# A change to a kernel

A Trainium2 kernel in Tile. Each change is traced through the code before it is run; then its result is given, and at the end why.

## The inputs

From the reference program:

~~~python
D_MODEL = 2048
BATCH = 1
SEQ = 256
DEPTH = 1
N_META = 16
BLOCK_Q = 128
D_MIX = D_MODEL
D_ATTN = D_MIX // 2
D_CONV = D_MIX - D_ATTN
ATTN_HEAD_DIM = 128
N_ATTN_HEADS = D_ATTN // ATTN_HEAD_DIM
CONV_GROUP_DIM = 128
N_CONV_GROUPS = D_CONV // CONV_GROUP_DIM
GROUP_DIM = 128
N_GROUPS = D_MIX // GROUP_DIM
CONV_WIDTH = 3
D_FF = -(-8 * D_MODEL // (3 * 256)) * 256
D_IN = 3 * D_ATTN + 3 * D_CONV + N_ATTN_HEADS
EPS = 1e-6
NEG = -1e30
GRID_W = 64
CTX_LEN = 256
MLA_HEADS = 8
MLA_NOPE = 128
MLA_ROPE = 64
MLA_V = 128
MLA_Q_RANK = 512
MLA_KV_RANK = 512
MLA_SCALE = (MLA_NOPE + MLA_ROPE) ** -0.5
ROPE_BASE = 10000.0
NA_HEADS = 4
NA_HEAD_DIM = 128
NA_KH = 8
NA_KW = 16
NA_SCALE = NA_HEAD_DIM ** -0.5
FN_GROUPS = 4
FN_CH = 128
MLA_WIDTH = MLA_HEADS * MLA_V
NA_WIDTH = NA_HEADS * NA_HEAD_DIM
FN_WIDTH = FN_GROUPS * FN_CH
MIX_WIDTH = MLA_WIDTH + NA_WIDTH + FN_WIDTH
IN_SPLITS = (MLA_Q_RANK, MLA_KV_RANK, MLA_ROPE, NA_WIDTH, NA_WIDTH, NA_WIDTH, FN_WIDTH)
def setup_inputs(seed=0):
    out = dict(first_inputs(seed))
    for name, value in second_inputs(seed + 1).items():
        if name != "x":
            out[name + "_2"] = value
    return out
def setup_inputs(seed=0):
    import zlib
    import numpy as np
    out = dict(_drawn_inputs(seed))
    spreads = {}
    factors = {'out_gain': 3.505,
     'norm_ffn': 4.808,
     'final_norm': 2.731,
     'g_attn_2': 8.0,
     'g_ffn_2': 4.315,
     'g_q_2': 8.0,
     'g_kv_2': 8.0,
     'na_rpb_2': 8.0,
     'conv_b_2': 4.97,
     'g_final_2': 2.781}
    for name, (base, spread) in spreads.items():
        noise = np.random.default_rng([zlib.crc32(name.encode()), seed]).standard_normal(out[name].shape)
        drawn = base * np.exp(spread * noise) if base else spread * noise
        out[name] = __import__('jax').numpy.asarray(drawn.astype(out[name].dtype))
    for name, factor in factors.items():
        out[name] = (out[name] * factor).astype(out[name].dtype)
    return out
~~~

## The kernel

This version passes the check below. Parts that the changes do not touch are left out, as marked.

~~~python
from contextlib import ExitStack
import numpy as np
import concourse.bacc as bacc
import concourse.bass as bass
import concourse.tile as tile
from concourse import mybir
from concourse.bass_utils import run_bass_kernel_spmd
F32 = mybir.dt.float32
F32R = mybir.dt.float32r
AF = mybir.ActivationFunctionType
ALU = mybir.AluOpType
AX = mybir.AxisListType
P = 128
D = 2048
KT = 16
S = 256
NM = 16
TX = S + NM
# ... lines 19 to 21 left out
NAS = 128 ** -0.5
MLAS = 192 ** -0.5
THIRDS = [(0, 16), (16, 30), (30, 44)]
LN_EXP = "natural_log_exp_and_others"
U = 8
BUFS = {
    "m0": 1, "m1": 1, "m2": 1, "m3": 1, "m4": 1, "m5": 1, "n4": 3, "s2a": 2, "s2b": 2, "s1a": 2, "s1b": 2,
    "s1c": 2, "gr": 2, "gv": 1, "gt": 1, "kr": 1, "nm": 2, "ll": 2, "mx": 2, "ca": 1, "cb": 1, "cc": 1,
}
PHASES = {"w1": 130, "w2": 264, "w3": 122, "w4": 264}
COLS = {}
def _cols():
    o = 0
    for name, n in (
        ("norm_mix", 16), ("out_gain", 16), ("norm_ffn", 16), ("final_norm", 16), ("g_attn", 16),
        ("g_ffn", 16), ("g_final", 16), ("g_q", 4), ("g_kv", 4), ("conv_w", 24), ("conv_w_2", 264),
        ("conv_b_2", 88), ("b_mod", 96), ("b_f", 1),
    ):
        COLS[name] = o
# ... lines 41 to 52 stand in the diff
        self.w_pool = ctx.enter_context(tc.tile_pool(name="wsplit", bufs=self.BUFS))
        self.hook = hook
        self.order = {n: [] for n in PHASES}
        self.pos = 0
        self.loaded = 0
        self.prepped = 0
        self.raw = {}
        self.units = {}
    def load(self, n):
        while self.loaded < min(n, len(self.drams)):
            name, c = self.drams[self.loaded]
            t = self.raw_pool.tile([P, U, P], F32, tag="raw", name="raw")
            self.nc.sync.dma_start(out=t, in_=self.dr[name][c])
            self.raw[self.loaded] = t
            self.loaded += 1
    def prep(self, u):
        while self.prepped <= min(u, len(self.drams) - 1):
            v = self.prepped
            self.load(v + 1)
            src = self.raw.pop(v)
# ... lines 73 to 79 stand in the diff
            self.prepped += 1
            self.hook()
    def take(self, key, look=None):
# ... lines 83 to 86 left out
        wh, wl = self.units[u]
        return wh, wl, i
    def pad(self):
        while self.pos % U:
            self.order[self.drams[self.pos // U][0]].append(None)
# ... lines 92 to 98 stand in the diff
    pp = ctx.enter_context(tc.tile_pool(name="pp", bufs=3, space=bass.MemoryType.PSUM))
    ps2 = ctx.enter_context(tc.tile_pool(name="ps2", bufs=2, space=bass.MemoryType.PSUM))
    ps1 = ctx.enter_context(tc.tile_pool(name="ps1", bufs=1, space=bass.MemoryType.PSUM))
    tasks = []
    def tick():
        for g in list(tasks):
            try:
# ... lines 106 to 111 stand in the diff
    def pj():
        return pp.tile([P, 512], F32, tag="pj", name="pj")
# ... lines 114 to 186 stand in the diff
        o = COLS[name] + i
        return cols[:, o:o + n]
# ... lines 189 to 194 stand in the diff
            tl, i = self.t[k]
            return tl[:, i, 0, a:b]
        def l(self, k, a=None, b=None):
            tl, i = self.t[k]
            return tl[:, i, 1, a:b]
    def slots_a(n):
        return Act([
            (big.tile([P, 8, 2, n], F32R, tag="A1", name="A1"), 8),
            (big.tile([P, 4, 2, n], F32R, tag="A2a", name="A2a"), 4),
            (big.tile([P, 4, 2, n], F32R, tag="A2b", name="A2b"), 4),
        ])
    def slots_b(n):
        return Act([
            (big.tile([P, 8, 2, n], F32R, tag="B1", name="B1"), 8),
            (big.tile([P, 8, 2, n], F32R, tag="B2", name="B2"), 8),
        ])
    def split_from(act, k, src):
# ... lines 212 to 219 stand in the diff
    def proj(keys, act, ks, a, b, mid=None):
        pss = [pj() for _ in keys]
# ... lines 222 to 229 stand in the diff
        for k in range(nk):
            if taken is None:
                tk = [ws.take((w, k, c0 + c)) for c in range(4)]
            else:
                tk = taken[k]
            wh, wl, i = tk[0]
            assert i % 4 == 0
            for t, ps in zip(toks, pss):
                xh, xl = act.h(k, P * t, P * t + P), act.l(k, P * t, P * t + P)
# ... lines 239 to 242 left out
    def po(shape=(P, 512)):
        return ps1.tile(list(shape), F32, tag="po", name="po")
    def rsqrt(v, out):
        t = st([P, v.shape[-1]], "gt")
        A.activation(out, v, AF.Ln)
        A.activation(out, out, AF.Exp, scale=-0.5)
        A.activation(t, out, AF.Square)
        V.scalar_tensor_tensor(out=t, in0=t, scalar=-0.5, in1=v, op0=ALU.mult, op1=ALU.mult)
        V.scalar_tensor_tensor(out=out, in0=t, scalar=1.5, in1=out, op0=ALU.add, op1=ALU.mult)
    def rstd_of(ps, n, out):
        v = st([P, out.shape[-1]], "gv")
        V.tensor_scalar(v, ps, 1.0 / n, EPS, op0=ALU.mult, op1=ALU.add)
# ... lines 255 to 260 stand in the diff
        A.activation(h, resid[:, k, :], AF.Copy, scale=g)
# ... lines 262 to 299 stand in the diff
        z, t, s = (ft[:, i, :] for i in range(3))
# ... lines 301 to 309 stand in the diff
        V.tensor_tensor(s, s, t, op=ALU.mult)
        V.tensor_tensor(w, s, s, op=ALU.mult)
# ... lines 312 to 317 stand in the diff
            out=csum[0][:, 256:], in0=q, scalar=-2.0, in1=z, op0=ALU.mult, op1=ALU.add
        )
        step, cur = 1, 0
        while step < TX:
            a, b = csum[cur], csum[1 - cur]
# ... lines 323 to 338 stand in the diff
            ps = ps2.tile([P, 512], F32, tag="S", name="S")
            T.matmul(ps[:, :n], lhsT=q[:, P * i:P * i + P], rhs=k[:, :n], start=True, stop=False)
            T.matmul(ps[:, :n], lhsT=sel[:, P * h:P * h + P], rhs=cs[:, 256:256 + n], start=False, stop=True)
            sc.append(ps)
# ... lines 343 to 347 left out
        prob = []
        nm = st([P, 2], "nm")
# ... lines 350 to 358 left out
        for i, n in ((0, 144), (1, TX)):
            A.activation(
                prob[i], prob[i], AF.Exp, bias=nm[:, i:i + 1], scale=-1.0, accum_out=l[:, i:i + 1]
            )
        V.reciprocal(l, l)
# ... lines 364 to 369 stand in the diff
        T.transpose(t0[:, 128:256], prob[1][:, 16:144], ident)
        T.transpose(t0[:, 256:384], prob[1][:, 144:272], ident)
        T.transpose(t1[0:16, 0:128], prob[0][:, 0:16], ident)
        T.transpose(t1[0:16, 128:256], prob[1][:, 0:16], ident)
# ... lines 374 to 378 left out
        ps = po()
# ... lines 380 to 383 left out
        sq = st([P, S], "s1c")
# ... lines 385 to 389 left out
        V.scalar_tensor_tensor(out=q, in0=ps[:, :S], scalar=NAS, in1=rstd[:, NM:], op0=ALU.mult, op1=ALU.mult)
# ... lines 391 to 395 left out
    def first_group():
        pss = [pj() for _ in range(3)]
        keys = [("w_in_f", 0), ("w_in", 0), ("w_in", 8)]
        rng = [(0, TX), (NM, TX), (0, TX)]
# ... lines 400 to 504 stand in the diff
                V.tensor_tensor(acc2, acc2, sq, op=ALU.add)
    ctx_state = {}
    def mod_finish_a():
        for t, n in ((modx, 96), (modc, 32)):
# ... lines 509 to 514 left out
    def mod_finish_b():
        V.tensor_tensor(modx[:, 0, 32:96], modx[:, 0, 32:96], modx[:, 1, 32:96], op=ALU.add)
        V.tensor_tensor(modx[:, 0, 32:96], modx[:, 0, 32:96], col("b_mod", 32, 64), op=ALU.add)
        V.scalar_tensor_tensor(
# ... lines 519 to 535 stand in the diff
        for g in range(4):
            t = st([P, 4, S], "n4") if g else ca
            G.dma_start(out=t, in_=d["ctxT"][:, 4 * g:4 * g + 4, :])
            A.activation(t, t, AF.Square)
# ... lines 540 to 545 left out
        ps = po()
        T.matmul(ps[:, :S], lhsT=ones, rhs=ca[:, 0, :], start=True, stop=True)
        rc = st([P, S], "gr")
        rstd_of(ps[:, :S], D, rc)
        yield
        ch = slots_b(S)
        ctx_state["h"] = ch
# ... lines 553 to 595 stand in the diff
        r2 = st([P, S], "gr")
# ... lines 597 to 602 stand in the diff
        rstd_of(t, D, r2)
        yield
        for g in range(4):
            for i in range(4):
                k = 4 * g + i
                V.scalar_tensor_tensor(
# ... lines 609 to 615 stand in the diff
    kr = st([P, 512], "kr")
    ckvc = st([P, 4, S], "m4")
    def kn(h):
# ... lines 619 to 621 left out
    ch = ctx_state["h"]
    dftl = st([P, 2, 2, S], "ca")
    G.dma_start(out=dftl, in_=d["dftl"])
    cb = st([P, 4, S], "cb")
    rope, wfn = cb[:, 0:2, :], cb[:, 2:4, :].rearrange("p a (b c) -> p (a b) c", c=P)
    G.dma_start(out=rope, in_=d["rope"])
    G.dma_start(out=wfn, in_=d["w_fnet"])
    cc = st([P, 3 * P], "cc")
    perm, dftc = cc[:, 0:P], cc[:, P:]
# ... lines 631 to 669 stand in the diff
    def y2_split(tl, i, src):
        h = tl[:, i, 0, :]
        A.copy(h, src)
        V.tensor_tensor(tl[:, i, 1, :], src, h.bitcast(F32), op=ALU.subtract)
    def softmax_tail(prob, l):
# ... lines 675 to 681 stand in the diff
            for t in range(2):
                for qi in range(2):
                    kt = 2 * half + t
                    T.transpose(
                        tp[:, 256 * t + P * qi:256 * t + P * qi + P], prob[qi][:, P * kt:P * kt + P], ident
                    )
            pt = st([P, 512], "s2b")
            if half == 0:
                A.copy(pt, tp)
# ... lines 691 to 697 stand in the diff
                ps[:, :S], lhsT=vsl(kt), rhs=pts[kt // 2][:, 256 * (kt % 2):256 * (kt % 2) + 256],
                start=kt == 0, stop=kt == 3,
            )
        y2_split(tl, i, ps[:, :S])
# ... lines 702 to 707 stand in the diff
        prob = []
        for qi in range(2):
            ps = ps2.tile([P, 512], F32, tag="S", name="S")
            T.matmul(ps, lhsT=qn[:, h, P * qi:P * qi + P], rhs=kn(h), start=True, stop=True)
            p = pr[:, qi, :]
            V.tensor_tensor_reduce(p, ps, p, -1.0, -NEG * 10, ALU.add, ALU.min, nm[:, qi:qi + 1])
            A.activation(p, p, AF.Exp, bias=nm[:, qi:qi + 1], scale=-1.0, accum_out=l[:, qi:qi + 1])
# ... lines 715 to 730 stand in the diff
                T.matmul(
                    ps[:, :S], lhsT=xc[:, t, cs_, :], rhs=dftl[:, t, cs_, :], start=n == 0, stop=n == 3
# ... lines 733 to 741 stand in the diff
        for g in gens:
            yield from g
            yield
    for c in range(4):
        ps = proj([("qn", c)], xh, ALLK, 0, S)[0]
        A.activation(qn[:, c, :], ps[:, :S], AF.Copy, scale=NAS)
    for c in range(4):
        ps = proj([("kn", c)], xh, ALLK, 0, S)[0]
# ... lines 750 to 778 stand in the diff
        t = st([P, S], "s1c")
# ... lines 780 to 791 stand in the diff
        if g == 0:
            t0 = big.tile([P, 4, 512], F32, tag="A2b", name="vm0")
            vm[g] = [t0[:, t, :] for t in range(4)]
        else:
            t2 = [st([P, 2, 512], "m%d" % i) for i in (2, 3)]
            vm[g] = [t2[t // 2][:, t % 2, :] for t in range(4)]
        for pair in range(2):
            pss = proj_nat("uv", ckvn, 4, (2 * pair, 2 * pair + 1), 4 * g, taken=tk)
            for i, ps in enumerate(pss):
                if i == 0:
# ... lines 802 to 809 stand in the diff
        mx = st([P, 2], "mx")
        nm = st([P, 2], "nm")
        l = st([P, 2], "ll")
        prob = []
        for qi in range(2):
            ps = ps2.tile([P, 512], F32, tag="S", name="S")
            T.matmul(ps, lhsT=q[:, P * qi:P * qi + P], rhs=k, start=True, stop=False)
            T.matmul(ps, lhsT=qr[e:e + 64, P * qi:P * qi + P], rhs=kr[e:e + 64, :], start=False, stop=True)
            V.tensor_reduce(mx[:, qi:qi + 1], ps, axis=AX.X, op=ALU.max)
            V.tensor_scalar(nm[:, qi:qi + 1], mx[:, qi:qi + 1], -MLAS, None, op0=ALU.mult)
            p = pr[:, qi, :]
            A.activation(p, ps, AF.Exp, bias=nm[:, qi:qi + 1], scale=MLAS, accum_out=l[:, qi:qi + 1])
            prob.append(p)
# ... lines 823 to 875 stand in the diff
        w = [col("conv_w_2", 88 * j + c) for j in range(3)]
        A.activation(y, ps[:, :S], AF.Identity, scale=w[1], bias=col("conv_b_2", c))
        V.scalar_tensor_tensor(
            out=y[:, 1:], in0=ps[:, 0:S - 1], scalar=w[0], in1=y[:, 1:], op0=ALU.mult, op1=ALU.add
# ... lines 880 to 884 left out
    first = True
    for ti, (f0, f1) in enumerate(THIRDS):
# ... lines 887 to 889 left out
        while i < len(lst):
            n = 3 if first else 1
            first = False
            keys = [("w_up2", c) for c in lst[i:i + n]]
            pss = proj(keys, hf2, ALLK, 0, S)
# ... lines 895 to 903 left out
        last = ti == 2
        for j in range(KT):
# ... lines 906 to 908 left out
            V.scalar_tensor_tensor(
                out=xr[:, j, :], in0=ps[:, :S], scalar=modx[:, 0, 80 + j:81 + j], in1=xr[:, j, :],
                op0=ALU.mult, op1=ALU.add,
            )
# ... lines 913 to 919 stand in the diff
    T.matmul(ps[:, :S], lhsT=ones, rhs=acc[:, :S], start=True, stop=True)
    r = st([P, S], "gr")
    rstd_of(ps[:, :S], D, r)
# ... lines 923 to 946 left out
def _constants():
# ... lines 948 to 954 left out
    sel = np.zeros((8, 8, P), np.float32)
    for h in range(8):
        sel[h, h] = -1.0
# ... lines 958 to 981 left out
def _na_bias(rpb):
# ... lines 983 to 987 left out
    rc = np.where(inside, w[None, :] - w[:, None] + 15, 0)
# ... lines 989 to 996 left out
):
# ... lines 998 to 1000 left out
    cols = np.zeros((P, NCOLS), np.float32)
# ... lines 1002 to 1015 left out
    for nm, a in (("c_bc", c_2), ("cc_bc", c_ctx_2)):
# ... lines 1017 to 1046 left out
~~~

## The check

Each version is built for the chip and then run in the instruction-level simulator with its race detector on. The run must end, and the outputs must be finite and agree with the reference within bounds. A version can fail by a data race, a semaphore race, a deadlock, NaN or inf, wrong values, a read of memory that it has not written, or a refusal by the build. The simulator fills memory that was never written with NaN and refuses most reads of bytes that still belong to an earlier tile. Tile gives a tile its slot at its first write; tiles of one tag take their slots in the order in which the code first writes them, while other ready work may be reordered; a deadlock over slots is found when the kernel is built.

## Change 1, to the kernel above

~~~diff
--- before.py
+++ after.py
@@ -41,12 +41,40 @@
         o += n
     return o
 NCOLS = _cols()
+class Meter:
+    def __init__(self, engine, cost):
+        self.engine, self.cost, self.t = engine, cost, 0.0
+    def __getattr__(self, name):
+        f = getattr(self.engine, name)
+        def call(*args, **kw):
+            self.t += self.cost(name, args, kw)
+            return f(*args, **kw)
+        return call
+def _free(ap):
+    n = 1
+    for x in ap.shape[1:]:
+        n *= x
+    return n
+def _dve_cost(name, args, kw):
+    out = args[0] if args else kw["out"]
+    if name == "memset":
+        return 0.0
+    n = _free(args[1]) if name == "tensor_reduce" else _free(out)
+    return 65 + n / (1.92 if name == "tensor_scalar" else 0.96)
+def _pe_cost(name, args, kw):
+    rhs = kw.get("rhs", args[1] if len(args) > 1 else None)
+    n = _free(rhs)
+    if name == "transpose":
+        return 110.0
+    if rhs.dtype == F32R:
+        return 213.0 if n < 256 else 2 + n / 2.4
+    return 8 + 4 * n / 2.4
 class Stream:
     RAW = 4
     BUFS = 4
     LOOK = 3
-    def __init__(self, nc, ctx, tc, drams, hook):
-        self.nc = nc
+    def __init__(self, nc, vector, ctx, tc, drams, hook):
+        self.nc, self.vector = nc, vector
         self.drams = [(n, c) for n, cnt in PHASES.items() for c in range(cnt)]
         self.dr = drams
         self.raw_pool = ctx.enter_context(tc.tile_pool(name="wraw", bufs=self.RAW))
@@ -73,7 +101,7 @@
             wh = self.w_pool.tile([P, U, P], F32R, tag="wh", name="wh")
             wl = self.w_pool.tile([P, U, P], F32R, tag="wl", name="wl")
             self.nc.scalar.copy(wh, src)
-            self.nc.vector.tensor_tensor(wl, src, wh.bitcast(F32), op=ALU.subtract)
+            self.vector.tensor_tensor(wl, src, wh.bitcast(F32), op=ALU.subtract)
             self.units[v] = (wh, wl)
             self.units.pop(v - self.BUFS, None)
             self.load(v + 1 + self.RAW)
@@ -92,7 +120,7 @@
             self.pos += 1
 def body(tc, d, ctx):
     nc = tc.nc
-    V, A, T, G = nc.vector, nc.scalar, nc.tensor, nc.gpsimd
+    V, A, T, G = Meter(nc.vector, _dve_cost), nc.scalar, Meter(nc.tensor, _pe_cost), nc.gpsimd
     const = ctx.enter_context(tc.tile_pool(name="const", bufs=1))
     big = ctx.enter_context(tc.tile_pool(name="big", bufs=1))
     scr = ctx.enter_context(tc.tile_pool(name="scr", bufs=1))
@@ -106,6 +134,12 @@
                 next(g)
             except StopIteration:
                 tasks.remove(g)
+    def go(g):
+        if next(g, tasks) is not tasks:
+            tasks.append(g)
+    def drain_until(act, k):
+        while k not in act.done:
+            tick()
     def drain():
         while tasks:
             tick()
@@ -114,73 +148,80 @@
     def st(shape, tag, dt=F32):
         return scr.tile(shape, dt, tag=tag, name=tag, bufs=BUFS[tag])
     MODW = 1024
-    mod = {"credit": 0.0, "rate": 0.0, "i": 0, "ld": 0}
+    mod = {"i": 0, "ld": 0, "on": False, "ln": True}
     mod_list = [("A", kh, ct) for kh in range(2) for ct in range(32)]
     mod_list += [("B", kh, ct) for kh in range(2) for ct in range(32, 96)]
     mod_raw = {}
     mod_bc = {}
     modx = const.tile([P, 2, 96], F32, name="modx")
     modc = const.tile([P, 2, 32], F32, name="modc")
-    def mod_load():
-        while mod["ld"] < min(mod["i"] + 3, len(mod_list)):
-            _, kh, ct = mod_list[mod["ld"]]
-            t = st([P, MODW], "m%d" % (mod["ld"] % 3))
-            G.dma_start(out=t, in_=d["w_mod"][kh, ct])
-            mod_raw[mod["ld"]] = t
-            mod["ld"] += 1
-    def mod_steps():
-        i = mod["i"]
-        if i >= len(mod_list):
-            return
-        sec, kh, ct = mod_list[i]
+    def mod_load_one():
+        sec, kh, ct = mod_list[mod["ld"]]
         if (sec, kh) not in mod_bc:
             mod_bc.clear()
             t = st([P, MODW], "m3")
             G.dma_start(out=t, in_=d["c_bc"][kh])
-            A.activation(t, t, AF.Silu)
             tt = None
             if sec == "A":
                 tt = st([P, MODW], "m4")
                 G.dma_start(out=tt, in_=d["cc_bc"][kh])
-                A.activation(tt, tt, AF.Silu)
             mod_bc[sec, kh] = (t, tt)
-            if mod["ln"]:
-                A.preload_act_table_set(LN_EXP)
-        mod_load()
-        t, tt = mod_bc[sec, kh]
-        raw = mod_raw.pop(i)
-        if sec == "A":
-            junk = st([P, MODW], "m5", mybir.dt.bfloat16)
-            V.tensor_tensor_reduce(junk, raw, tt, 1.0, 0.0, ALU.mult, ALU.add, modc[:, kh, ct:ct + 1])
-            yield
-        V.tensor_tensor_reduce(raw, raw, t, 1.0, 0.0, ALU.mult, ALU.add, modx[:, kh, ct:ct + 1])
-        mod["i"] += 1
-        mod_load()
-        yield
+        t = st([P, MODW], "m%d" % (mod["ld"] % 3))
+        G.dma_start(out=t, in_=d["w_mod"][kh, ct])
+        mod_raw[mod["ld"]] = t
+        mod["ld"] += 1
+    def mod_load():
+        i = mod["i"]
+        while mod["ld"] < min(i + 3, len(mod_list)) and mod_list[mod["ld"]][:2] == mod_list[i][:2]:
+            mod_load_one()
     def mod_gen():
         while mod["i"] < len(mod_list):
-            yield from mod_steps()
-    mod["ln"] = True
+            i = mod["i"]
+            sec, kh, ct = mod_list[i]
+            mod_load()
+            t, tt = mod_bc[sec, kh]
+            if i == 0 or mod_list[i - 1][:2] != (sec, kh):
+                yield
+                yield
+                A.activation(t, t, AF.Silu)
+                if tt is not None:
+                    A.activation(tt, tt, AF.Silu)
+                if mod["ln"]:
+                    A.preload_act_table_set(LN_EXP)
+                yield
+            raw = mod_raw.pop(i)
+            if sec == "A":
+                junk = st([P, MODW], "m5", mybir.dt.bfloat16)
+                V.tensor_tensor_reduce(junk, raw, tt, 1.0, 0.0, ALU.mult, ALU.add, modc[:, kh, ct:ct + 1])
+                yield
+            V.tensor_tensor_reduce(raw, raw, t, 1.0, 0.0, ALU.mult, ALU.add, modx[:, kh, ct:ct + 1])
+            mod["i"] += 1
+            if mod["i"] < len(mod_list):
+                mod_load()
+            yield
     mod["gen"] = mod_gen()
     def mod_one():
         next(mod["gen"], None)
     def hook():
-        mod["credit"] += mod["rate"]
-        while mod["credit"] >= 1.0:
-            mod["credit"] -= 1.0
-            mod_one()
-    ws = Stream(nc, ctx, tc, d, hook)
+        tick()
+        V.t = max(V.t, T.t - 3000)
+        if mod["on"] and mod["i"] < len(mod_list):
+            while V.t + 1000 < T.t and mod["i"] < len(mod_list):
+                t = V.t
+                mod_one()
+                if V.t == t:
+                    break
+    ws = Stream(nc, V, ctx, tc, d, hook)
     cols = const.tile([P, NCOLS], F32, name="cols")
-    A.dma_start(out=cols, in_=d["cols"])
+    A.preload_act_table_set(LN_EXP)
+    nc.sync.dma_start(out=cols, in_=d["cols"])
     resid = const.tile([P, KT, TX], F32, name="resid")
     xr = resid[:, :, NM:TX]
     for g in range(4):
-        A.dma_start(out=resid[:, 4 * g:4 * g + 4, :], in_=d["xT"][:, 4 * g:4 * g + 4, :])
-        if g == 0:
-            ws.load(1)
-    ws.load(ws.RAW)
+        nc.sync.dma_start(out=resid[:, 4 * g:4 * g + 4, :], in_=d["xT"][:, 4 * g:4 * g + 4, :])
+        ws.load(g + 1)
     ident = const.tile([P, P], F32, name="ident")
-    A.dma_start(out=ident, in_=d["ident"])
+    nc.sync.dma_start(out=ident, in_=d["ident"])
     ones = const.tile([P, P], F32, name="ones")
     V.memset(ones, 1.0)
     def col(name, i, n=1):
@@ -189,6 +230,7 @@
     class Act:
         def __init__(self, parts):
             self.t = []
+            self.done = set()
             for tl, n in parts:
                 self.t += [(tl, i) for i in range(n)]
         def h(self, k, a=None, b=None):
@@ -212,8 +254,10 @@
         h = act.h(k)
         A.copy(h, src)
         V.tensor_tensor(act.l(k), src, h.bitcast(F32), op=ALU.subtract)
+        act.done.add(k)
     def mm3(out, tk, act, k, a, b, start, stop):
         wh, wl, i = tk
+        assert k in act.done
         T.matmul(out, lhsT=wh[:, i, :], rhs=act.h(k, a, b), start=start, stop=False)
         T.matmul(out, lhsT=wh[:, i, :], rhs=act.l(k, a, b), start=False, stop=False)
         T.matmul(out, lhsT=wl[:, i, :], rhs=act.h(k, a, b), start=False, stop=stop)
@@ -222,8 +266,8 @@
         for n, k in enumerate(ks):
             for (w, c), ps in zip(keys, pss):
                 mm3(ps[:, :b - a], ws.take((w, k, c)), act, k, a, b, n == 0, n == len(ks) - 1)
-            if mid is not None and n == mid[0]:
-                mid[1]()
+            if mid is not None:
+                mid(n)
         return pss
     def proj_nat(w, act, nk, toks, c0, look=None, taken=None):
         pss = [pj() for _ in toks]
@@ -255,6 +299,7 @@
         rsqrt(v, out)
     h1 = slots_b(TX)
     acc = const.tile([P, 512], F32, name="acc")
+    accs = st([P, TX], "s2b")
     def x_prep(k):
         g = col("norm_mix", k)
         h = h1.h(k)
@@ -262,38 +307,43 @@
         V.scalar_tensor_tensor(
             out=h1.l(k), in0=resid[:, k, :], scalar=g, in1=h.bitcast(F32), op0=ALU.mult, op1=ALU.subtract
         )
+        h1.done.add(k)
+        x = resid[:, k, :]
         if k == 0:
-            G.tensor_tensor(acc[:, :TX], resid[:, k, :], resid[:, k, :], op=ALU.mult)
+            G.tensor_tensor(acc[:, :TX], x, x, op=ALU.mult)
+        elif k < 10:
+            sq = st([P, TX], "s1c")
+            G.tensor_tensor(sq, x, x, op=ALU.mult)
+            G.tensor_tensor(acc[:, :TX], acc[:, :TX], sq, op=ALU.add)
+        elif k == 10:
+            A.activation(accs, x, AF.Square)
         else:
-            sq = st([P, TX], "s1c")
-            G.tensor_tensor(sq, resid[:, k, :], resid[:, k, :], op=ALU.mult)
-            G.tensor_tensor(acc[:, :TX], acc[:, :TX], sq, op=ALU.add)
+            sq = st([P, TX], "s1b")
+            A.activation(sq, x, AF.Square)
+            V.tensor_tensor(accs, accs, sq, op=ALU.add)
     rstds = st([P, 2, TX], "kr")
     rstd, rstd_sq = rstds[:, 0, :], rstds[:, 1, :]
     def x_stat():
         ps = po()
-        T.matmul(ps[:, :TX], lhsT=ones, rhs=acc[:, :TX], start=True, stop=True)
+        T.matmul(ps[:, :TX], lhsT=ones, rhs=accs, start=True, stop=False)
+        T.matmul(ps[:, :TX], lhsT=ones, rhs=acc[:, :TX], start=False, stop=True)
         rstd_of(ps[:, :TX], D, rstd)
         A.activation(rstd_sq, rstd, AF.Square)
-    A.preload_act_table_set(LN_EXP)
     for k in range(KT):
         x_prep(k)
-        if k == 1:
-            ws.prep(0)
-        if k == 4:
-            ws.prep(1)
-        if k == 8:
-            ws.prep(2)
+        if k in (0, 2, 5):
+            ws.prep(ws.prepped)
     masks = st([P, 144 + TX], "cc")
-    A.dma_start(out=masks, in_=d["masks"])
+    nc.sync.dma_start(out=masks, in_=d["masks"])
     mask0, mask1 = masks[:, 0:144], masks[:, 144:]
     sel = st([8, 8 * P], "ca")
-    A.dma_start(out=sel, in_=d["sel"])
+    nc.sync.dma_start(out=sel, in_=d["sel"])
     csums = st([8, 2, 256 + TX], "cb")
     csum = [csums[:, 0, :], csums[:, 1, :]]
     V.memset(csums[:, :, 0:256], 0.0)
     y1 = slots_a(S)
     ALLK = list(range(KT))
+    cs_box = {}
     def f_evac(ps):
         ft = st([8, 3, TX], "n4")
         fw = st([8, 2, TX], "n4")
@@ -301,9 +351,11 @@
         w, q = fw[:, 0, :], fw[:, 1, :]
         V.tensor_tensor(z, ps[0:8, :TX], rstd[0:8, :], op=ALU.mult)
         V.tensor_scalar(z, z, col("b_f", 0)[0:8], None, op0=ALU.add)
+        yield
         A.activation(t, z, AF.Abs)
         A.activation(t, t, AF.Tanh, scale=0.5)
         A.preload_act_table_set(LN_EXP)
+        yield
         V.tensor_scalar(s, t, 3.0, None, op0=ALU.add)
         V.reciprocal(s, s)
         V.tensor_scalar(t, t, -1.0, 1.0, op0=ALU.mult, op1=ALU.add)
@@ -312,6 +364,7 @@
         V.tensor_scalar(q, w, 1.0 / 17.0, None, op0=ALU.mult)
         for i in range(7, 0, -1):
             V.scalar_tensor_tensor(out=q, in0=q, scalar=1.0 / (2 * i + 1), in1=w, op0=ALU.add, op1=ALU.mult)
+        yield
         V.scalar_tensor_tensor(out=q, in0=q, scalar=1.0, in1=s, op0=ALU.add, op1=ALU.mult)
         V.tensor_scalar(z, z, 0.0, None, op0=ALU.min)
         V.scalar_tensor_tensor(
@@ -323,16 +376,24 @@
             V.tensor_tensor(b[:, 256:], a[:, 256:], a[:, 256 - step:256 + TX - step], op=ALU.add)
             step *= 2
             cur = 1 - cur
-        return csum[cur]
+            if step == 16:
+                yield
+        cs_box["t"] = csum[cur]
     def gnorm(z, sq, j):
+        yield
         yield
         ps = po()
         T.matmul(ps[:, :S], lhsT=ones, rhs=sq, start=True, stop=True)
         r = st([P, S], "gr")
         rstd_of(ps[:, :S], P, r)
+        yield
         V.scalar_tensor_tensor(out=z, in0=z, scalar=col("out_gain", j), in1=r, op0=ALU.mult, op1=ALU.mult)
         split_from(y1, j, z)
-    def attn1(h, q, hd, cs):
+    def attn1(h, q, hd):
+        while "t" not in cs_box:
+            yield
+        yield
+        cs = cs_box["t"]
         k, vt = hd[:, 0:TX], hd[:, TX:2 * TX]
         sc = []
         for i, n in ((0, 144), (1, TX)):
@@ -364,6 +425,7 @@
         for i, n in ((0, 144), (1, TX)):
             V.tensor_scalar(prob[i], prob[i], l[:, i:i + 1], None, op0=ALU.mult)
         yield
+        yield
         t0 = ps2.tile([P, 512], F32, tag="T", name="T0")
         t1 = ps2.tile([P, 512], F32, tag="T", name="T1")
         T.transpose(t0[:, 0:128], prob[0][:, 16:144], ident)
@@ -400,105 +462,116 @@
         for k in ALLK:
             for (w, c), (a, b), ps in zip(keys, rng, pss):
                 mm3(ps[:, :b - a], ws.take((w, k, c)), h1, k, a, b, k == 0, k == KT - 1)
-            if k == 14:
+            if k == 13:
                 x_stat()
         return pss
-    mod["rate"] = 0.5
     pf, pq, pk = first_group()
     q = q_evac(pq)
-    cs = f_evac(pf)
     hd = head_tile()
     kv_evac(pk, hd[:, 0:TX])
+    go(f_evac(pf))
+    mod["on"] = True
     for h in range(8):
         if h > 0:
             q = q_evac(proj([("w_in", h)], h1, ALLK, NM, TX)[0])
-            tick()
             hd = head_tile()
             kv_evac(proj([("w_in", 8 + h)], h1, ALLK, 0, TX)[0], hd[:, 0:TX])
-            tick()
         kv_evac(proj([("w_in", 16 + h)], h1, ALLK, 0, TX)[0], hd[:, TX:2 * TX])
-        tasks.append(attn1(h, q, hd, cs))
-        tick()
-    def conv1(j):
+        go(attn1(h, q, hd))
+    def conv_mix(ps, gc, u, y, box, j):
+        V.tensor_tensor(u, ps[:, :258], gc, op=ALU.mult)
+        V.tensor_tensor(u, u, rstd_sq[:, 14:TX], op=ALU.mult)
+        yield
+        A.activation(y, u[:, 2:258], AF.Copy, scale=col("conv_w", 16 + j))
+        yield
+        V.scalar_tensor_tensor(out=y, in0=u[:, 1:257], scalar=col("conv_w", 8 + j), in1=y, op0=ALU.mult, op1=ALU.add)
+        V.scalar_tensor_tensor(out=y, in0=u[:, 0:256], scalar=col("conv_w", j), in1=y, op0=ALU.mult, op1=ALU.add)
+        V.tensor_tensor(y, y, rstd[:, NM:], op=ALU.mult)
+        box.append(y)
+    def conv_out(ps, box, j):
+        while not box:
+            yield
+        y = box[0]
+        z = st([P, S], "s1b")
+        sq = st([P, S], "s1c")
+        V.tensor_tensor(z, ps[:, :S], y, op=ALU.mult)
+        yield
+        A.activation(sq, z, AF.Square)
+        yield from gnorm(z, sq, 8 + j)
+    for j in range(8):
         ps = proj([("w_in", 32 + j)], h1, ALLK, 14, TX)[0]
         cv = st([P, 3, TX], "n4")
         gc, u, y = cv[:, 0, :258], cv[:, 1, :258], cv[:, 2, :S]
         A.copy(gc, ps[:, :258])
-        tick()
-        ps = proj([("w_in", 40 + j)], h1, ALLK, 14, TX)[0]
-        V.tensor_tensor(u, ps[:, :258], gc, op=ALU.mult)
-        V.tensor_tensor(u, u, rstd_sq[:, 14:TX], op=ALU.mult)
-        A.activation(y, u[:, 2:258], AF.Copy, scale=col("conv_w", 16 + j))
-        V.scalar_tensor_tensor(out=y, in0=u[:, 1:257], scalar=col("conv_w", 8 + j), in1=y, op0=ALU.mult, op1=ALU.add)
-        V.scalar_tensor_tensor(out=y, in0=u[:, 0:256], scalar=col("conv_w", j), in1=y, op0=ALU.mult, op1=ALU.add)
-        V.tensor_tensor(y, y, rstd[:, NM:], op=ALU.mult)
-        tick()
-        ps = proj([("w_in", 24 + j)], h1, ALLK, NM, TX)[0]
-        z = st([P, S], "s1b")
-        sq = st([P, S], "s1c")
-        V.tensor_tensor(z, ps[:, :S], y, op=ALU.mult)
-        A.activation(sq, z, AF.Square)
-        tasks.append(gnorm(z, sq, 8 + j))
-        next(tasks[-1])
-    for j in range(8):
-        conv1(j)
-        if j < 7:
-            tick()
+        box = []
+        go(conv_mix(proj([("w_in", 40 + j)], h1, ALLK, 14, TX)[0], gc, u, y, box, j))
+        go(conv_out(proj([("w_in", 24 + j)], h1, ALLK, NM, TX)[0], box, j))
     ws.pad()
     hf = slots_b(S)
-    def res_stat(j, first):
-        sq = st([P, S], "s1c")
-        A.activation(sq, xr[:, j, :], AF.Square)
+    def acc_add(sq, first):
         if first:
             V.tensor_copy(acc[:, :S], sq)
         else:
             V.tensor_tensor(acc[:, :S], acc[:, :S], sq, op=ALU.add)
     def out1_evac(ps, j):
         V.tensor_tensor(xr[:, j, :], xr[:, j, :], ps[:, :S], op=ALU.add)
+        yield
         g = col("norm_ffn", j)
         h = hf.h(j)
+        sq = st([P, S], "s1c")
         A.activation(h, xr[:, j, :], AF.Copy, scale=g)
+        A.activation(sq, xr[:, j, :], AF.Square)
+        yield
         V.scalar_tensor_tensor(
             out=hf.l(j), in0=xr[:, j, :], scalar=g, in1=h.bitcast(F32), op0=ALU.mult, op1=ALU.subtract
         )
-        res_stat(j, j == 0)
-    mod["rate"] = 1.0
+        hf.done.add(j)
+        acc_add(sq, j == 0)
     def groups_first(n, first):
         yield list(range(first))
         for j in range(first, n):
             yield [j]
-    def last_gnorm():
-        drain()
     for js in groups_first(KT, 3):
-        mid = (4, last_gnorm) if len(js) > 1 else None
+        mid = (lambda n: drain() if n == 14 else None) if len(js) > 1 else None
         pss = proj([("w_out", j) for j in js], y1, ALLK, 0, S, mid)
         for j, ps in zip(js, pss):
-            out1_evac(ps, j)
+            go(out1_evac(ps, j))
     ws.pad()
     rf = st([P, S], "kr")
     def ffn1_stat():
         ps = po()
         T.matmul(ps[:, :S], lhsT=ones, rhs=acc[:, :S], start=True, stop=True)
         rstd_of(ps[:, :S], D, rf)
-    def g_evac(ps):
-        t = st([P, S], "s1b")
+    def g_evac(ps, g):
+        t = g["t"] = st([P, S], "s1b")
         V.tensor_tensor(t, ps[:, :S], rf, op=ALU.mult)
+        yield
         A.activation(t, t, AF.Silu)
+        yield
         V.tensor_tensor(t, t, rf, op=ALU.mult)
-        return t
+        g["done"] = True
     def u_evac(ps, g, act, i):
+        while "done" not in g:
+            yield
+        g = g["t"]
         V.tensor_tensor(g, ps[:, :S], g, op=ALU.mult)
-        split_from(act, i, g)
-    mod["rate"] = 0.72
+        yield
+        h = act.h(i)
+        A.copy(h, g)
+        yield
+        V.tensor_tensor(act.l(i), g, h.bitcast(F32), op=ALU.subtract)
+        act.done.add(i)
     mod["ln"] = False
     act = slots_a(S)
     acc2 = acc
     def down1_evac(ps, j, last):
         V.tensor_tensor(xr[:, j, :], xr[:, j, :], ps[:, :S], op=ALU.add)
         if last:
+            yield
             sq = st([P, 512], "s2a")
             A.activation(sq[:, 0:S], xr[:, j, :], AF.Square)
             A.activation(sq[:, S:], xr[:, j, :], AF.Square, scale=col("final_norm", j))
+            yield
             if j == 0:
                 V.tensor_copy(acc2, sq)
             else:
@@ -519,17 +592,23 @@
             out=modx[:, 1, 64:80], in0=modx[:, 0, 64:80], scalar=1.0, in1=col("g_ffn", 0, 16),
             op0=ALU.add, op1=ALU.mult,
         )
-    def norm_group(src, r, gt, go, sht, sho, dst, g):
+    def norm_group(src, r, gt, go_, sht, sho, dst, g):
         t = st([P, 4, S], "n4")
         rb = r.unsqueeze(1).to_broadcast([P, 4, S])
         V.tensor_tensor(t, src, rb, op=ALU.mult)
+        yield
         for i in range(4):
             k = 4 * g + i
             A.activation(
                 t[:, i, :], t[:, i, :], AF.Identity,
-                scale=gt[:, go + k:go + k + 1], bias=sht[:, sho + k:sho + k + 1],
+                scale=gt[:, go_ + k:go_ + k + 1], bias=sht[:, sho + k:sho + k + 1],
             )
-            split_from(dst, k, t[:, i, :])
+            A.copy(dst.h(k), t[:, i, :])
+        yield
+        for i in range(4):
+            k = 4 * g + i
+            V.tensor_tensor(dst.l(k), t[:, i, :], dst.h(k).bitcast(F32), op=ALU.subtract)
+            dst.done.add(k)
     def ctx_prep():
         mod_finish_a()
         ca = st([P, 4, S], "n4")
@@ -553,43 +632,46 @@
         for g in range(4):
             t = st([P, 4, S], "n4")
             G.dma_start(out=t, in_=d["ctxT"][:, 4 * g:4 * g + 4, :])
-            norm_group(t, rc, modc[:, 1, :], 0, modc[:, 0, :], 0, ch, g)
-            yield
+            yield
+            yield from norm_group(t, rc, modc[:, 1, :], 0, modc[:, 0, :], 0, ch, g)
     first = True
     for ti, (f0, f1) in enumerate(THIRDS):
+        act.done.clear()
         lst = [(w, f) for f in range(f0, f1) for w in ("w_gate", "w_up")]
         g = None
         i = 0
         while i < len(lst):
             n = 3 if first else 1
-            mid = (8, ffn1_stat) if first else None
+            mid = (lambda n: ffn1_stat() if n == 8 else None) if first else None
             first = False
             keys = lst[i:i + n]
             pss = proj(keys, hf, ALLK, 0, S, mid)
             for (w, f), ps in zip(keys, pss):
                 if w == "w_gate":
-                    g = g_evac(ps)
+                    g = {}
+                    go(g_evac(ps, g))
                 else:
-                    u_evac(ps, g, act, f - f0)
+                    go(u_evac(ps, g, act, f - f0))
             i += n
-            tick()
         last = ti == 2
         if last:
             while mod["i"] < len(mod_list):
                 mod_one()
             A.preload_act_table_set(LN_EXP)
-            tasks.append(ctx_prep())
+            go(ctx_prep())
         for j in range(KT):
             ps = pj()
             for k in range(f0, f1):
+                if k == f1 - 1 and j == 0:
+                    drain_until(act, k - f0)
                 mm3(ps[:, :S], ws.take(("w_down", k, j)), act, k - f0, 0, S, k == f0, k == f1 - 1)
-            down1_evac(ps, j, last)
-            tick()
-    drain()
+            go(down1_evac(ps, j, last))
     ws.pad()
     mod_finish_b()
     xh = slots_a(S)
     def x2_norm():
+        for _ in range(4):
+            yield
         ps = po()
         T.matmul(ps, lhsT=ones, rhs=acc2, start=True, stop=True)
         r1 = st([P, S], "gr")
@@ -597,6 +679,7 @@
         v2 = st([P, S], "s1a")
         V.tensor_copy(v2, ps[:, S:])
         rstd_of(ps[:, :S], D, r1)
+        yield
         t = st([P, S], "s1a")
         V.tensor_tensor(t, r1, r1, op=ALU.mult)
         V.tensor_tensor(t, t, v2, op=ALU.mult)
@@ -609,7 +692,8 @@
                     out=xr[:, k, :], in0=xr[:, k, :], scalar=col("final_norm", k), in1=r1,
                     op0=ALU.mult, op1=ALU.mult,
                 )
-            norm_group(xr[:, 4 * g:4 * g + 4, :], r2, modx[:, 1, :], 0, modx[:, 0, :], 0, xh, g)
+            yield
+            yield from norm_group(xr[:, 4 * g:4 * g + 4, :], r2, modx[:, 1, :], 0, modx[:, 0, :], 0, xh, g)
             yield
     kns = [st([P, 2, 512], "m%d" % i) for i in range(2)]
     vns = [st([P, 2, 512], "m%d" % i) for i in (2, 3)]
@@ -631,39 +715,34 @@
     G.dma_start(out=perm, in_=d["perm"])
     G.dma_start(out=dftc, in_=d["dftc"])
     tasks.append(x2_norm())
-    def sum_sq4(src, n):
-        ps = po()
+    def lat_norm(src, gain):
         sq = st([P, 4, S], "n4")
         A.activation(sq, src, AF.Square)
+        yield
         V.tensor_tensor(sq[:, 0:2, :], sq[:, 0:2, :], sq[:, 2:4, :], op=ALU.add)
         V.tensor_tensor(sq[:, 0, :], sq[:, 0, :], sq[:, 1, :], op=ALU.add)
+        yield
+        yield
+        ps = po()
         T.matmul(ps[:, :S], lhsT=ones, rhs=sq[:, 0, :], start=True, stop=True)
-        return ps
-    def lat_norm(src, gain, dst, tag):
-        ps = sum_sq4(src, 4)
         r = st([P, S], "gr")
         rstd_of(ps[:, :S], 512, r)
+        yield
         for i in range(4):
             V.scalar_tensor_tensor(
                 out=src[:, i, :], in0=src[:, i, :], scalar=col(gain, i), in1=r, op0=ALU.mult, op1=ALU.mult
             )
-            if dst is not None:
-                dst(i)
-    tick()
     for c in range(4):
         ps = proj([("kn", c)], ch, ALLK, 0, S)[0]
         A.copy(kn(c)[:, S:], ps[:, :S])
-        tick()
     for c in range(4):
         ps = proj([("ckv", c)], ch, ALLK, 0, S)[0]
         A.copy(ckvc[:, c, :], ps[:, :S])
-        tick()
     ps = proj([("kr", 0)], ch, ALLK, 0, S)[0]
     A.copy(kr[:, S:], ps[:, :S])
-    lat_norm(ckvc, "g_kv", None, "c")
     for t, ps in enumerate(proj_nat("vn", ch, KT, (0, 1), 0)):
         A.copy(vn(2 + t), ps)
-    drain()
+    go(lat_norm(ckvc, "g_kv"))
     mla_in = big.tile([P, 16, S], F32, tag="B1", name="mla_in")
     qn, fx, cq, ckv = (mla_in[:, 4 * i:4 * i + 4, :] for i in range(4))
     y2b = big.tile([P, 8, 2, S], F32R, tag="B2", name="y2b")
@@ -675,7 +754,7 @@
         V.reciprocal(l, l)
         for i in range(2):
             V.tensor_scalar(prob[i], prob[i], l[:, i:i + 1], None, op0=ALU.mult)
-    def pv(prob, vsl, tl, i):
+    def pv(prob, vsl, tl, i, gap=2):
         pts = []
         for half in range(2):
             tp = ps2.tile([P, 512], F32, tag="T", name="T0")
@@ -691,7 +770,8 @@
             else:
                 V.tensor_copy(pt, tp)
             pts.append(pt)
-        yield
+        for _ in range(gap):
+            yield
         ps = po()
         for kt in range(4):
             T.matmul(
@@ -702,6 +782,7 @@
     def na_head(h):
         pr = st([P, 2, 512], "n4")
         G.dma_start(out=pr, in_=d["na_bias"][h])
+        yield
         yield
         nm = st([P, 2], "nm")
         l = st([P, 2], "ll")
@@ -715,16 +796,17 @@
             prob.append(p)
         softmax_tail(prob, l)
         yield
+        yield
         yield from pv(prob, lambda t: vn(t)[:, P * h:P * h + P], y2b, h)
     def fourier(g):
         x = fx[:, g, :]
         ps = ps2.tile([P, 512], F32, tag="S", name="S")
         for t in range(2):
             T.matmul(ps[:, 256 * t:256 * t + 256], lhsT=x[:, P * t:P * t + P], rhs=dftc, start=True, stop=True)
-        xc = st([P, 2, 2, P], "s2a")
+        xc = st([P, 2, 2, P], "n4")
         A.copy(xc.rearrange("p a b c -> p (a b c)"), ps)
         yield
-        ps = po()
+        ps = pj()
         n = 0
         for t in range(2):
             for cs_ in range(2):
@@ -733,9 +815,9 @@
                 )
                 n += 1
         sp = st([P, S], "s1c")
-        A.copy(sp, ps[:, :S])
-        yield
-        ps = po()
+        V.tensor_copy(sp, ps[:, :S])
+        yield
+        ps = ps2.tile([P, 512], F32, tag="T", name="T0")
         T.matmul(ps[:, :S], lhsT=wfn[:, g, :], rhs=sp, start=True, stop=True)
         y2_split(y2b, 4 + g, ps[:, :S])
     def seq(*gens):
@@ -750,29 +832,15 @@
         A.copy(kn(c)[:, :S], ps[:, :S])
     for t, ps in enumerate(proj_nat("vn", xh, KT, (0, 1), 0)):
         A.copy(vn(t), ps)
-    tasks.append(seq(na_head(0), na_head(1), na_head(2), na_head(3)))
+    go(seq(*(na_head(h) for h in range(4))))
+    for c in range(4):
+        ps = proj([("ckv", c)], xh, ALLK, 0, S)[0]
+        A.copy(ckv[:, c, :], ps[:, :S])
+    go(lat_norm(ckv, "g_kv"))
     for c in range(4):
         ps = proj([("cq", c)], xh, ALLK, 0, S)[0]
         A.copy(cq[:, c, :], ps[:, :S])
-        tick()
-    for c in range(4):
-        ps = proj([("ckv", c)], xh, ALLK, 0, S)[0]
-        A.copy(ckv[:, c, :], ps[:, :S])
-        tick()
-    ps = proj([("kr", 0)], xh, ALLK, 0, S)[0]
-    A.copy(kr[:, :S], ps[:, :S])
-    tick()
-    for c in range(4):
-        ps = proj([("fx", c)], xh, ALLK, 0, S)[0]
-        A.copy(fx[:, c, :], ps[:, :S])
-        tick()
-    ckvt = big.tile([P, 4, 2, 512], F32R, tag="A1", name="ckvn")
-    cqt = big.tile([P, 4, 2, S], F32R, tag="A2a", name="cqn")
-    ckvn, cqn = Act([(ckvt, 4)]), Act([(cqt, 4)])
-    def half_split(tl, i, a, src):
-        h = tl[:, i, 0, a:a + S]
-        A.copy(h, src)
-        V.tensor_tensor(tl[:, i, 1, a:a + S], src, h.bitcast(F32), op=ALU.subtract)
+    go(lat_norm(cq, "g_q"))
     def rope_apply(dst, raw):
         ps = po()
         T.matmul(ps[:, :S], lhsT=perm, rhs=raw, start=True, stop=True)
@@ -780,12 +848,38 @@
         V.tensor_tensor(t, ps[:, :S], rope[:, 1, :], op=ALU.mult)
         V.tensor_tensor(dst, raw, rope[:, 0, :], op=ALU.mult)
         V.tensor_tensor(dst, dst, t, op=ALU.add)
-    lat_norm(ckv, "g_kv", lambda i: half_split(ckvt, i, 0, ckv[:, i, :]), "x")
+    ps = proj([("kr", 0)], xh, ALLK, 0, S)[0]
+    A.copy(kr[:, :S], ps[:, :S])
+    for c in range(4):
+        ps = proj([("fx", c)], xh, ALLK, 0, S)[0]
+        A.copy(fx[:, c, :], ps[:, :S])
+    rope_apply(kr[:, :S], kr[:, :S])
+    four = [fourier(g) for g in range(4)]
+    for g in four[:2]:
+        next(g)
+    ckvt = big.tile([P, 4, 2, 512], F32R, tag="A1", name="ckvn")
+    cqt = big.tile([P, 4, 2, S], F32R, tag="A2a", name="cqn")
+    ckvn, cqn = Act([(ckvt, 4)]), Act([(cqt, 4)])
+    ckvn.done |= {0, 1, 2, 3}
+    cqn.done |= {0, 1, 2, 3}
+    def half_split(tl, i, a, src):
+        h = tl[:, i, 0, a:a + S]
+        A.copy(h, src)
+        V.tensor_tensor(tl[:, i, 1, a:a + S], src, h.bitcast(F32), op=ALU.subtract)
     for i in range(4):
+        half_split(ckvt, i, 0, ckv[:, i, :])
         half_split(ckvt, i, S, ckvc[:, i, :])
-    lat_norm(cq, "g_q", lambda i: half_split(cqt, i, 0, cq[:, i, :]), "q")
-    rope_apply(kr[:, :S], kr[:, :S])
-    tasks.append(seq(*(fourier(g) for g in range(4))))
+        next(four[i % 2], None)
+        if i == 1:
+            for g in four[2:]:
+                next(g)
+    for i in range(4):
+        half_split(cqt, i, 0, cq[:, i, :])
+        next(four[i % 2 + 2], None)
+    drain()
+    for g in four:
+        for _ in g:
+            pass
     vm = [None, None]
     def v_half(g):
         tk = [[ws.take(("uv", k, 4 * g + c), look=2 if k > 1 else None) for c in range(4)] for k in range(4)]
@@ -802,8 +896,12 @@
                     A.copy(vm[g][2 * pair + i], ps)
                 else:
                     V.tensor_copy(vm[g][2 * pair + i], ps)
-            tick()
     y2a_box = {}
+    slow = []
+    def tick_slow():
+        for g in list(slow):
+            if next(g, slow) is slow:
+                slow.remove(g)
     def mla_head(h, q, qr, k):
         e = 64 * (h % 2)
         pr = st([P, 2, 512], "n4")
@@ -823,53 +921,61 @@
         softmax_tail(prob, l)
         yield
         v = vm[h // 4]
-        yield from pv(prob, lambda t: v[t][:, P * (h % 4):P * (h % 4) + P], y2a_box["t"], h)
+        yield from pv(prob, lambda t: v[t][:, P * (h % 4):P * (h % 4) + P], y2a_box["t"], h, 1)
     KQ = list(range(4))
+    y2a_box["t"] = big.tile([P, 8, 2, S], F32R, tag="B1", name="y2a")
     qr = None
+    v_half(0)
     for h in range(8):
-        if h % 4 == 0:
-            v_half(h // 4)
-            if h == 0:
-                drain()
-                y2a_box["t"] = big.tile([P, 8, 2, S], F32R, tag="B1", name="y2a")
+        if h == 3:
+            v_half(1)
         if h % 2 == 0:
             ps = proj([("uqr", h // 2)], cqn, KQ, 0, S)[0]
             qr = st([P, S], "s1b")
             A.copy(qr, ps[:, :S])
-            tick()
-            rope_apply(qr, qr)
         ps = proj([("uqn", h)], cqn, KQ, 0, S)[0]
         q = st([P, S], "s1a")
         A.copy(q, ps[:, :S])
-        tick()
         ps = proj([("uk", h)], ckvn, KQ, 0, 512)[0]
         k_ = st([P, 512], "s2a")
         V.tensor_copy(k_, ps)
-        tick()
-        tasks.append(mla_head(h, q, qr, k_))
-        tick()
+        if h % 2 == 0:
+            rope_apply(qr, qr)
+        tick_slow()
+        slow.append(mla_head(h, q, qr, k_))
     ws.pad()
     y2 = Act([(y2a_box["t"], 8), (y2b, 8)])
+    y2.done |= set(range(16))
     K2 = list(range(8, 16)) + list(range(8))
     def out2_evac(ps, j):
         V.scalar_tensor_tensor(
             out=xr[:, j, :], in0=ps[:, :S], scalar=modx[:, 0, 32 + j:33 + j], in1=xr[:, j, :],
             op0=ALU.mult, op1=ALU.add,
         )
-        res_stat(j, j == 0)
+        yield
+        sq = st([P, S], "s1c")
+        A.activation(sq, xr[:, j, :], AF.Square)
+        yield
+        acc_add(sq, j == 0)
+    def out2_mid(n):
+        if n in (1, 5, 9):
+            tick_slow()
+        if n == 9:
+            assert not slow
     for js in groups_first(KT, 3):
-        mid = (1, drain) if len(js) > 1 else None
-        pss = proj([("w_out2", j) for j in js], y2, K2, 0, S, mid)
+        pss = proj([("w_out2", j) for j in js], y2, K2, 0, S, out2_mid if len(js) > 1 else None)
         for j, ps in zip(js, pss):
-            out2_evac(ps, j)
+            go(out2_evac(ps, j))
     ws.pad()
     hf2 = slots_a(S)
+    drain()
     ps = po()
     T.matmul(ps[:, :S], lhsT=ones, rhs=acc[:, :S], start=True, stop=True)
     r = st([P, S], "gr")
     rstd_of(ps[:, :S], D, r)
     for g in range(4):
-        norm_group(xr[:, 4 * g:4 * g + 4, :], r, modx[:, 1, :], 64, modx[:, 0, :], 48, hf2, g)
+        for _ in norm_group(xr[:, 4 * g:4 * g + 4, :], r, modx[:, 1, :], 64, modx[:, 0, :], 48, hf2, g):
+            pass
     act2 = slots_b(S)
     def conv_evac(ps, c, tag):
         y = st([P, S], tag)
@@ -913,7 +1019,9 @@
             if last:
                 if j == 0:
                     A.preload_act_table_set(LN_EXP)
-                res_stat(j, j == 0)
+                sq = st([P, S], "s1c")
+                A.activation(sq, xr[:, j, :], AF.Square)
+                acc_add(sq, j == 0)
                 A.activation(xr[:, j, :], xr[:, j, :], AF.Copy, scale=col("g_final", j))
     ws.pad()
     ps = po()
~~~

### Trace

1. Hunks in order.
- `Meter`, `_free`, `_dve_cost`, `_pe_cost`: cost-counting proxies around `nc.vector` and `nc.tensor`.
- `Stream`: takes `V`; `wl` goes through it.
- `go`, `drain_until`: task helpers.
- Modulation loader: tags m0 to m5, sections split, `hook` now calls `tick()`.
- Start: loads move to the sync queue.
- `Act.done`: an assertion in `mm3`.
- `x_prep`: `accs` (s2b), squares split between GpSimd and ScalarE (s1c, s1b); `x_stat` sums two matmuls, at k == 13.
- `f_evac`, conv, `out1_evac`, FFN evacuations, `norm_group`: made into generators; `gnorm` and `attn1` get more yields.
- `drain()` calls removed before `mod_finish_b` and after the context projections.
- `lat_norm`, `na_head`, `pv`, `fourier` (xc in n4, PSUM from pj and T), `slow` list for MLA heads, `v_half(1)` at h == 3, `out2_mid`.

2. Meter. `__getattr__` runs only for missing names, so `V.t = max(V.t, T.t - 3000)` sets a plain field. Calls carry the output as `args[0]` or `kw["out"]`; matmuls carry `rhs=`; transposes carry `args[1]`. Each is an access pattern or tile with shape and dtype. `self.vector` is `V`, with `wl` positional. The calls reach the engine unchanged.

3. Does `hook` loop for ever or re-enter? Generators in `tasks` never call `ws.take`, so `tick` is not nested. The modulation loop breaks on `if V.t == t: break`. It ends.

4. Modulation. At i = 0, `mod_load` fetches 0, 1, 2 into m0, m1, m2, and the broadcast rows into m3 and m4. After item 0, i = 1 and item 3 takes m0, whose last read is already issued. At i = 31, `ld` stops at 32 by the section test. Then i = 32: the load clears `mod_bc` and puts new rows in m3 and m4, after the last reads of the old ones. In the next pass `mod_bc[sec, kh]` exists, and Silu runs because `mod_list[31][:2]` differs. At i = 191, i becomes 192 and the guard skips the load. `mod_finish_a` is met only after `while mod["i"] < len(mod_list)`.

5. Start-up. Four `ws.load(g + 1)` calls fill the four raw slots; the fifth load follows `ws.prep`'s reads of raw 0. That load waits on copies that need no later DMA of the sync queue (`masks`, `sel`). No cycle. `accs` is written at k == 10 by ScalarE before k = 11 to 15 add to it; `acc` holds k = 0 to 9. Both are F32, summed start=True, then stop=True in one bank. All sixteen squares are counted once. GpSimd touches only SBUF, as the Trainium skill's PSUM page requires.

6. Is `cs_box` read before it is set? `attn1` loops on `while "t" not in cs_box`. `f_evac` has four yields and finishes on tick 4. A 16-tile projection is two units, two ticks, so head 0 starts during head 1's projections. Later heads come six ticks apart. Lines inside `attn1` and `head_tile` are left out; their tags are not visible.

7. Conv. `conv_mix` fills `box` on its second tick; `conv_out` starts after another projection, two ticks later. Its `ps` is read before pj wraps over three slots. `conv_out` needs four ticks more to reach `split_from`. For j = 7, k = 15 is done during the w_out group, at the latest by `drain() if n == 14`, before n = 15. For j = 6, six ticks of j = 7 precede. The `mm3` assertion holds.

8. Three evacuations in one tick: s1c has two slots, yet `out1_evac` 0, 1, 2 each write `sq` before any `acc_add`. Does square 2 block for ever? `acc_add` 0 needs only sq0 and `acc`, not square 2, so it is ready work and frees sq0. No cycle. `out2_evac` has the same shape. The `acc` order stays 0, 1, 2 by task order.

9. `ffn1_stat` at n == 8 comes after 27 takes, four units; `out1_evac(15)` needs two ticks. `acc` is complete when read.

10. FFN. `g_evac` finishes two ticks after its start, the length of the up projection; `u_evac` then needs two more. s1b holds at most the two live gates. In the down projection `drain_until(act, k - f0)` guards the last k; k = f1 - 2 had four ticks. `act.done.clear()` follows the finish of the earlier third, whose last entry was awaited.

11. Removed drain before `mod_finish_b`. The last third's down is 16 × 14 = 224 tiles, 28 ticks. `ctx_prep` shows 12 yields in the norm loop and a handful before; part of it is left out. About 18 fits. `down1_evac(15)` finishes at tick 2 and `x2_norm` waits four yields before reading `acc2`.

12. Removed drain before `xh` is read. Context projections: 4 + 4 + 1 projections give 18 ticks, vn 64 tiles give 8, in all 26. `x2_norm` yields 4, 1, 1 and four times 4: the last `done.add` is on tick 22. `xh` is complete for qn. r1 and r2 keep both gr slots, but `lat_norm(ckvc)` begins after tick 26.

13. Latents. `lat_norm` needs four ticks after `go`; after the cq one come kr and fx, ten ticks. `half_split` reads finished values, ckvc included.

14. Fourier and n4 (three slots). One `pr` of `na_head` may live, plus xc0 and xc1. xc2 and xc3 are first written after the second stages of groups 0 and 1 have read xc0 and xc1, so slots free. sp: two s1c live; groups 0 and 1 finish at i = 2 and 3 before groups 2 and 3 write theirs. pj has no projection open here. All four have ended by the end of the cqt loop, before y2a takes B1.

15. MLA `slow`. Head h takes step 1 at iteration h + 1, step 2 at h + 2, step 3 at h + 3. q(h) is read before q(h + 2) is written; s1a and s2a have two slots. qr of one pair is read by its odd head after the next pair's qr is written: two s1b slots suffice. Two s2b `pt` tiles are read by the older head's step 3 before the younger head's step 2 writes, by list order. `vm[1]` is set at h == 3; head 4 uses it at iteration 6, and its m2, m3 slots are free because the na heads were drained.

16. `v_half(1)` alignment: 16 + 12 + 8 + 12 = 48 tiles past an aligned point, a multiple of 8. Its 16 tiles are two units; look 3 on the first and 2 on the second both stop at u + 3, four buffers. No slot deadlock.

17. `out2_mid`. After h = 7, heads 5, 6, 7 remain. n = 1 finishes 5, n = 5 finishes 6, n = 9 finishes 7, so `assert not slow` holds. K2 reads k = 5, 6, 7 at n = 13, 14, 15, after those writes. `drain()` before the last statistic finishes `out2_evac(15)`.

18. Does the `mm3` assertion hold for `act2`? The lines that write it are left out; `split_from` adds to `done`, but its use there is unseen. No judgement follows from it.

19. Weighing. No fault was found in the printed lines. The riskiest new access is the read of `xh` without a drain, closed by 22 ticks against 26 and by `assert k in act.done`. Next is w_out2's read of y2a, closed by n = 9. The residual risk is slot order in left-out lines of `attn1`. The forecast is a pass.

Verdict before the run: it passes the check (chance of passing: 80 in 100).

### Result

The version deadlocked.

~~~text
DeadlockException: Deadlock detected!
Tile m2_4524 (needed by I-4525, InstDMACopy from kernel.py::170) is waiting for a slot of tag 'm2' (without tag= or offset=, a tile's tag is its name) of pool 'scr' (bufs=1); all of that tag's slots are held by m2_4235.
Tile s1c_4380 (needed by I-4382, InstActivation from kernel.py::523) is waiting for a slot of tag 's1c' (without tag= or offset=, a tile's tag is its name) of pool 'scr' (bufs=2); all of that tag's slots are held by s1c_4374, s1c_4377.
Tile raw_4411 (needed by I-4412, InstDMACopy from kernel.py::93) is waiting for a slot of tag 'raw' (without tag= or offset=, a tile's tag is its name) of pool 'wraw' (bufs=4); all of that tag's slots are held by raw_4265, raw_4300, raw_4333, raw_4372.
If the tiles on a line above must be live at the same time, raise bufs= for their tag or give some of them another tag.
  line 1106, in kernel: nc, order = build()
  line 1048, in build: with tile.TileContext(nc) as tc, ExitStack() as ctx:
~~~

## Trying a fix

Kernel.py::523 is the Square in `out1_evac`. For the first three blocks, one tick writes s1c_4374, s1c_4377 and s1c_4380. The added `yield` leaves every `acc_add` to the next tick. Before that tick `prep` traces the copy to `wh`, the subtraction to `wl` and the load of raw_4411. ScalarE halts at I-4382, so the later copy cannot run; VectorE stands at `wl`, with `acc_add` for block 0 behind it, and s1c_4374 stays held. Step 8 relied on that addition overtaking; the message shows no rescue. raw_4265 likely awaits that copy, and m2_4235 a VectorE reduction: followers. A square must be consumed before a third is requested. `out2_evac` repeats the slip. Pairing square and addition in one step needs no SBUF; a third slot would.

~~~diff
--- before.py
+++ after.py
@@ -519,7 +519,5 @@
         g = col("norm_ffn", j)
         h = hf.h(j)
-        sq = st([P, S], "s1c")
         A.activation(h, xr[:, j, :], AF.Copy, scale=g)
-        A.activation(sq, xr[:, j, :], AF.Square)
         yield
         V.scalar_tensor_tensor(
@@ -527,4 +525,6 @@
         )
         hf.done.add(j)
+        sq = st([P, S], "s1c")
+        A.activation(sq, xr[:, j, :], AF.Square)
         acc_add(sq, j == 0)
     def groups_first(n, first):
@@ -956,5 +956,4 @@
         sq = st([P, S], "s1c")
         A.activation(sq, xr[:, j, :], AF.Square)
-        yield
         acc_add(sq, j == 0)
     def out2_mid(n):
~~~

Each square is now followed by its addition before the next task requests `s1c`, so the third square waits only on earlier work and two slots suffice. `acc` is complete no later than before, and no tile grows. The final-norm squares in `s2a` fall on different ticks, and the FFN gates keep two `s1b` slots. The main risk is a second deadlock or race in later phases that the scheduler had not reached, including left-out lines. Chance of passing: 77 in 100.

The patched version passed the check.

The run confirms that no deadlock over slots remains; the patched version was not run on a chip. The patch cures the fault for the check. It gives up the separate tick between square and addition, so `acc_add` can wait for ScalarE within one step, and `out2_evac` loses one yield. The `out2_evac` hunk was never run alone, so its need is not proven.

## Why change 1 failed

A slot frees only after its tile's last use. Where generators are stepped together, that use can come after work that `prep` has meanwhile given to the same engines, and a wait for the slot that stands ahead of that work can close a cycle. The rule follows from the slot rules of the check and from engines that keep the order in which they were given their work; that the additions did not overtake is inferred from the message. Before the change, `res_stat` squared and added straight through, which protected the two slots.

On a chip. The build stops while the instructions are being ordered, so no program exists and nothing reaches a chip.

The trace in hindsight. Step 8 stood at the exact place, counted the squares against the two slots and asked the right question. It closed it with "`acc_add` 0 needs only sq0 and `acc`, not square 2, so it is ready work and frees sq0." That checked data dependencies only and assumed that `acc_add` could pass whatever VectorE had been given earlier. Writing out what ScalarE and VectorE are each issued between the two ticks, `prep` included, would have shown the loop.

Step 8 also cleared `out2_evac` as "the same shape". It likewise puts three squares in one tick; whether it would stop the build by itself was not run, and the patched version pairs square and addition there too. Step 19 found no fault in the printed lines and placed the residual risk of slot order in left-out lines of `attn1`; the fault lay in printed lines.

To carry over. When straight-line evacuations become generators stepped together, count the tiles of one tag that are written before the first of them is released, in one tick or over several, against its slots. If they exceed them, list what each engine is issued before the releasing instruction, the work done around the hook included.
